# Transformer blocks with several attention kinds and FFN over 256 tokens

A Trainium2 kernel in Tile, and a series of changes to it. Each change is traced through the code, then its result is given.

`Net` records every operation in `Order`, which notes the tiles each one reads and writes, and `issue` then plays a cost model over the engines and emits the calls in the order that the model gives. Weights stream from `wstream` by DMA and are split into a high and a low `F32R` part, so `gx` and `gw` form each product from three matmuls into one PSUM bank. PSUM is divided into four `g` tiles and four `a` tiles of one bank each, and many large SBUF tiles share the 26 slots of tag `h`. `head_pairs` computes logits for pairs of heads into `a` tiles, `soft` turns them into probabilities, and a bundle of `values` matmuls writes the head outputs. In the forget-gate part `cum` is transposed into `sums`, whose masked planes add the difference of cumulative sums to the logits as one more matmul term.

## The inputs

The reference program's inputs, by name, type and shape:

~~~text
x: float32 [1, 256, 1024]
ab_w_in: float32 [1, 1024, 1440]
ab_q_norm: float32 [1, 384]
ab_w_uq: float32 [1, 384, 768]
ab_kv_norm: float32 [1, 256]
ab_w_ukv: float32 [1, 256, 1024]
ab_sinks: float32 [1, 8]
ab_w_out: float32 [1, 1024, 1024]
cd_w_in: float32 [1, 1024, 3080]
cd_b_forget: float32 [1, 8]
cd_rel_bias: float32 [1, 320, 8]
cd_w_out: float32 [1, 1024, 1024]
ln1_g: float32 [2, 1024]
ln1_b: float32 [2, 1024]
ffn_w_gate: float32 [2, 1024, 2816]
ffn_w_up: float32 [2, 1024, 2816]
ffn_w_down: float32 [2, 2816, 1024]
ln2_g: float32 [2, 1024]
ln2_b: float32 [2, 1024]
mem_2: float32 [1, 256, 1024]
norm_g_2: float32 [1, 1024]
mem_norm_g_2: float32 [1, 1024]
final_norm_g_2: float32 [1024]
w_in_2: float32 [1, 1024, 9472]
w_mem_kv_2: float32 [1, 1024, 1024]
gmlp_ln_g_2: float32 [1, 768]
w_spatial_2: float32 [1, 6, 128, 128]
b_spatial_2: float32 [1, 6, 128]
w_branch_a_2: float32 [1, 768, 1024]
w_branch_b_2: float32 [1, 768, 1024]
w_branch_c_2: float32 [1, 512, 1024]
w_out_2: float32 [1, 1024, 1024]
~~~

## The kernel

This version passes the check below. Parts that the changes do not touch are left out, as marked.

~~~python
import bisect
import heapq
from contextlib import ExitStack, contextmanager
import numpy as np
import concourse.bass as bass
import concourse.tile as tile
from concourse import mybir
from concourse._compat import with_exitstack
F32 = mybir.dt.float32
F32R = mybir.dt.float32r
AF = mybir.ActivationFunctionType
OP = mybir.AluOpType
AX = mybir.AxisListType
D = 1024
S = 256
KT = D // 128
DFF = 2816
FT = DFF // 128
ALPHA = 4.0 ** 0.25
BIG = 1e30
HUGE = 3.0e38
MLA_SCALE = 96.0 ** -0.5
HD_SCALE = 64.0 ** -0.5
HD2_SCALE = 128.0 ** -0.5
CH = 1032
SLOTS = 26
FIRST = 24
WARM = 7
WSIZE = (1024 * 1440 + 384 * 768 + 256 * 1024 + 1024 * 1024 + 1024 * 3080 + 1024 * 1024
         + 2 * 3 * 1024 * DFF + 1024 * 9472 + 1024 * 1024 + 768 * 1024 * 2 + 512 * 1024 + 1024 * 1024
         + 2 * S * D)
def ar(a, n):
    return list(range(a, a + n))
class Order:
    SLACK = 600.0
    LAT = {("PE", "ACT"): 200.0, ("PE", "DVE"): 200.0, ("DVE", "ACT"): 130.0, ("ACT", "DVE"): 140.0,
           ("ACT", "PE"): 220.0 + SLACK, ("DVE", "PE"): 210.0 + SLACK, ("DVE", "POOL"): 200.0, ("POOL", "DVE"): 60.0, ("POOL", "PE"): 200.0,
           ("DVE", "DVE"): 130.0}
    TABLE = {AF.Silu: "silu", AF.Exp: "exp", AF.Tanh: "exp", AF.Ln: "ln"}
    DMA_LAT = 1900.0
    DMA_RATE = 340.0
    AHEAD = 16000.0
    PATIENCE = {"DVE": 150.0, "ACT": 400.0}
    RESERVE = {'a': 1, 's2': 6, 's1': 3, 'si': 1, 's12': 1, 'h': 3}
    class Eng:
        def __init__(self, order, name, real):
            self._o, self._n, self._r = order, name, real
        def __getattr__(self, m):
            return lambda *a, **k: self._o.add(self._n, self._r, m, a, k)
    def __init__(self, nc):
        self.ops, self.tiles, self.masks = [], {}, {}
        self.shift, self.pe, self.one = 0, [], None
        E = Order.Eng
        self.tensor, self.vector = E(self, "PE", nc.tensor), E(self, "DVE", nc.vector)
        self.scalar, self.gpsimd = E(self, "ACT", nc.scalar), E(self, "POOL", nc.gpsimd)
        self.sync = E(self, "SP", nc.sync)
    @contextmanager
    def bundle(self, cost):
        self.one = (cost, [])
        yield
        self.one = None
    def tile(self, pool, shape, dt, name, tag, bufs):
        t = pool.tile(shape, dt, name=name, tag=tag, bufs=bufs)
        f = int(np.prod(shape[1:]))
        psum = t.space == bass.MemoryType.PSUM
        self.tiles[t.tensor.name] = dict(tag=tag, bufs=bufs, f=f, psum=psum, w=[], r=[], users=set(), no=None)
        return t
    def region(self, ap, full):
        t = self.tiles.get(ap.tensor.name)
        if t is None:
            return None
# ... lines 72 to 76 left out
        if m is None:
            if full:
                m = (1 << (4 * f)) - 1
            else:
                idx = np.array([f0])
                for st, n in ap.ap[1:]:
                    idx = (idx[:, None] + st * np.arange(n)[None, :]).reshape(-1)
                b = np.zeros(f, np.uint8)
                b[idx] = 1
                one = int.from_bytes(np.packbits(b, bitorder="little").tobytes(), "little")
                m = 0
                for q in range(p0 // 32, (p0 + num - 1) // 32 + 1):
                    m |= one << (q * f)
            self.masks[key] = m
        return t, m
    @staticmethod
    def cost(eng, m, a, k, aps):
        n = lambda ap: int(np.prod(ap.shape[1:]))
        if eng == "PE":
            if m == "transpose":
                return 109.0
            lhsT, rhs = a[1], a[2]
            cols, rows = n(lhsT), n(rhs)
            if lhsT.dtype == F32R:
                return max(rows, 128) * 0.4453 + 4.0
            return 4 * max(rows, 32) * 0.4219 + 2.0
        if m == "dma_start":
            return 60.0
        w = n(aps[0])
        half = 115.0 if aps[0].shape[0] <= 64 else 0.0
        psum = any(x.space == bass.MemoryType.PSUM for x in aps)
        if eng == "ACT":
            e = (51 if aps[1].space == bass.MemoryType.PSUM else 94) + 0.833 * w + half
            return e + 93 * (("accum_out" in k) + isinstance(k.get("bias"), bass.AP) + isinstance(k.get("scale"), bass.AP))
        if eng == "DVE":
            if m == "reciprocal":
                return 100.0
            if m in ("bn_stats", "tensor_reduce"):
                return 70 + 1.04 * n(a[1])
            ptrs = 65 * sum(1 for x in list(a[2:]) + list(k.values()) if isinstance(x, bass.AP) and n(x) == 1 and w > 2)
            if m == "tensor_tensor_reduce":
                return 69 + 1.04 * w
            if m in ("tensor_copy", "tensor_scalar") and not psum:
                return 65 + 0.52 * w + ptrs
            return 69 + 1.04 * w + ptrs + half
        if m == "tensor_tensor":
            return 460.0
        return 250.0
    def add(self, eng, real, m, a, k):
        ap_in = [x for x in list(a[1:]) + [v for kk, v in k.items() if kk not in ("out", "accum_out")]
                 if isinstance(x, bass.AP)]
        ap_out = [x for x in [a[0] if a else k["out"]] + ([k["accum_out"]] if "accum_out" in k else [])]
        if self.one and self.one[1]:
            o = self.one[1][0]
            assert o["eng"] == eng == "PE"
            o["calls"].append((real, m, a, k))
        else:
            o = dict(i=len(self.ops), eng=eng, calls=[(real, m, a, k)], deps=set(), tiles=set(),
                     prio=len(self.ops) + self.shift)
        for aps, wr in ((ap_in, False), (ap_out, True)):
            for ap in aps:
                full = ap.tensor.name in self.tiles and self.tiles[ap.tensor.name]["psum"] and eng != "PE"
                got = self.region(ap, full)
                if got is None:
# ... lines 141 to 151 left out
                else:
                    t["r"].append((o["i"], mask))
                t["users"].add(o["i"])
                o["tiles"].add(ap.tensor.name)
# ... lines 156 to 171 left out
    def issue(self):
# ... lines 173 to 216 left out
        def wake(g):
            for e, it in g["wait"]:
                heapq.heappush(ready[e], it)
            g["wait"] = []
        while done < len(ops):
            for e in engs:
# ... lines 223 to 225 left out
                while ready[e]:
                    it = heapq.heappop(ready[e])
                    o = ops[it[1]]
                    wait = self.PATIENCE.get(e)
                    if wait and any(ops[u]["prio"] < it[0] and now < due[u] < min(now + wait, now + o["cost"]) for u in soon[e]):
                        held.append(it)
                        continue
                    want = need(o)
                    if isinstance(want, str):
                        tags[want]["wait"].append((e, it))
                        continue
                    for tag, ts in want.items():
# ... lines 238 to 241 left out
                        while g["next"] < len(g["seq"]) and self.tiles[g["seq"][g["next"]]]["got"]:
                            g["next"] += 1
                        if g["wait"] and g["free"]:
                            wake(g)
                    end = now + o["cost"]
# ... lines 247 to 286 left out
            while ev and ev[0][0] <= now:
# ... lines 288 to 301 left out
                if kind == 3:
                    for t in ops[i]["tiles"]:
                        d = self.tiles[t]
                        d["left"] -= 1
                        if not d["left"]:
                            tags[d["tag"]]["free"] += 1
                            wake(tags[d["tag"]])
        self.end = max(free_at.values())
        self.busy = {e: sum(o["cost"] for o in ops if o["eng"] == e) for e in engs}
        for o in seq:
            for real, m, a, k in o["calls"]:
                getattr(real, m)(*a, **k)
class Net:
    def __init__(self, tc, ctx, a):
        ctx.enter_context(tc.manual_schedule())
        self.tc, self.nc, self.a = tc, Order(tc.nc), a
        self.specs, self.off = [], 0
        P = lambda name, bufs, **k: ctx.enter_context(tc.tile_pool(name=name, bufs=bufs, **k))
        pools = {}
        def pool(name, bufs, **k):
            p = P(name, bufs, **k)
            return lambda shape, dt, tag, bufs=bufs: self.nc.tile(p, shape, dt, self.nm(tag), tag, bufs)
        self.rawp = pool("raw", 5)
        self.one = pool("one", 1)
        self.hp = pool("h", SLOTS)
        self.gbp = pool("gb", 3)
        self.lp = pool("lp", 4)
        self.ptp = pool("pt", 6)
        self.sp = pool("small", 8)
        self.tmpp = pool("tmp", 3)
        self.ps = pool("ps", 4, space=bass.MemoryType.PSUM)
        self.n = 0
    def nm(self, s):
        self.n += 1
        return f"{s}{self.n}"
    def h(self, shape, dt=F32):
        return self.hp(shape, dt, tag="h")
    def small(self, *shape):
        return self.sp([128, *shape], F32, tag="s%d" % int(np.prod(shape)),
                            bufs={1: 8, 2: 16, 3: 2, 12: 2, 16: 2}[int(np.prod(shape))])
    def pg(self):
        return self.ps([128, 512], F32, tag="g", bufs=4)
    def pa(self):
        return self.ps([128, 512], F32, tag="a", bufs=4)
    def block(self, spec, nk, nc_, out=None, pool=None):
        nc = self.nc
        raw = self.raw(spec, nk, nc_, pool)
        if out is None:
            wh = self.hp([128, nk, nc_], F32R, tag="h")
            wl = self.hp([128, nk, nc_], F32R, tag="h")
        else:
            wh, wl = out
        nc.scalar.activation(wh, raw, AF.Copy)
        nc.vector.tensor_tensor(wl, raw, wh.bitcast(F32), op=OP.subtract)
        return wh, wl
    def raw(self, spec, nk, nc_, pool=None):
        nc = self.nc
        n = nk * nc_
        raw = pool([128, nk, nc_], F32, tag="h") if pool else self.rawp([128, nk, nc_], F32, tag="raw")
        src = self.a["wstream"][self.off:self.off + 128 * n].rearrange("(p n) -> p n", p=128)
        nc.sync.dma_start(raw.rearrange("p a b -> p (a b)"), src, early=True)
        self.off += 128 * n
        self.specs.append(spec)
        return raw
    def w(self, name, li, rows, cols, pool=None):
        n = len(cols)
        kc = max(1, CH // n)
        out = []
        for k0 in range(0, len(rows), kc):
            r = rows[k0:k0 + kc]
            wh, wl = self.block((name, li, r, cols), len(r), n, pool=pool)
            out += [(wh[:, i, :], wl[:, i, :]) for i in range(len(r))]
        return out
    def kt(self, n, base=0):
        return [ar(base + 128 * k, 128) for k in range(n)]
    def gx(self, out, x, w, first=True, last=True):
        mm = self.nc.tensor.matmul
        n = len(w)
        for i, ((xh, xl), (wh, wl)) in enumerate(zip(x, w)):
            mm(out, xh, wh, start=first and i == 0, stop=False)
            mm(out, xh, wl, start=False, stop=False)
            mm(out, xl, wh, start=False, stop=last and i == n - 1)
    def gw(self, out, x, w, c0, m=128):
        mm = self.nc.tensor.matmul
        n = len(w)
        for i, ((xh, xl), (wh, wl)) in enumerate(zip(x, w)):
            mm(out, wh[:, c0:c0 + m], xh, start=i == 0, stop=False)
            mm(out, wl[:, c0:c0 + m], xh, start=False, stop=False)
            mm(out, wh[:, c0:c0 + m], xl, start=False, stop=i == n - 1)
    def hilo(self, hi, lo, src, scale=None):
        if scale is None:
            self.nc.scalar.activation(hi, src, AF.Copy)
            self.nc.vector.tensor_tensor(lo, src, hi.bitcast(F32), op=OP.subtract)
        else:
            self.nc.scalar.activation(hi, src, AF.Copy, scale=scale)
            self.nc.vector.scalar_tensor_tensor(lo, src, scale, hi.bitcast(F32), op0=OP.mult, op1=OP.subtract)
    def tok(self, xk, t):
        return [(hi[:, t * 128:(t + 1) * 128], lo[:, t * 128:(t + 1) * 128]) for hi, lo in xk]
    def new_xT(self):
        t = self.one([128, 2, KT, S], F32R, tag="xT")
        return t, [(t[:, 0, k, :], t[:, 1, k, :]) for k in range(KT)]
    def to_xT(self, src, t, xt):
        nc = self.nc
        for hf in range(2):
            p = self.pa()
            for j in range(4):
                k = 4 * hf + j
                nc.tensor.transpose(p[:, j * 128:(j + 1) * 128], src[:, k * 128:(k + 1) * 128], self.ident)
            pv = p.rearrange("p (k n) -> p k n", k=4)
            self.hilo(xt(0, hf)[:, :, t * 128:(t + 1) * 128], xt(1, hf)[:, :, t * 128:(t + 1) * 128], pv)
    def bcast(self, name, n, off=0, tile_=None):
        if tile_ is None:
            tile_ = self.gbp([128, n], F32, tag="gb")
        src = self.a[name]
        self.nc.sync.dma_start(tile_, bass.AP(tensor=src.tensor, offset=src.offset + off, ap=[[0, 128], [1, n]]))
        return tile_
    def rstd(self, var, eps, scale=1.0, r=None):
        nc = self.nc
        v = self.small(1)
        nc.vector.tensor_scalar(v, var, scale, eps, op0=OP.mult, op1=OP.add)
        r = self.small(1) if r is None else r
        nc.gpsimd.tensor_tensor(r, v, self.mhalf, op=OP.pow)
        return r
    def resid_ln(self, t, banks, g, b, xt):
# ... lines 426 to 438 left out
        if xt is not None:
            self.to_xT(x, t, xt)
    def sumsq(self, src):
        ss = self.small(1)
        n = src.shape[-1]
        y = self.tmpp([128, D], F32, tag="y", bufs=1)
        self.nc.scalar.activation(y[:, :n], src, AF.Square, accum_out=ss)
        return ss
    def probs(self, L, exps, rs, nm, sign, blocks, es=None, lo=None):
# ... lines 448 to 468 left out
        return pt
    def logits(self, qk, s):
        n = len(qk) - 1
        return ([(s[:, 0:128], q[:, 0:128], k[:, 0:128], i == 0, i == n) for i, (q, k) in enumerate(qk)]
                + [(s[:, 128:384], q[:, 128:256], k, i == 0, i == n) for i, (q, k) in enumerate(qk)])
    def mms(self, calls):
        for out, l, r, first, last in calls:
            self.nc.tensor.matmul(out, l, r, start=first, stop=last)
    def soft(self, s, bias, sign=-1.0, sink=None):
        nc, V = self.nc, self.nc.vector
        L = self.lp([128, 512], F32, tag="L")
        nm = self.small(2)
        red, init = (OP.min, HUGE) if sign < 0 else (OP.max, -HUGE)
        if sink is not None:
            init = sink[0]
# ... lines 484 to 494 left out
        return self.probs((L, L), exps, rs, nm, sign, [0, 128, 256], es)
    def values(self, pt, v, out):
        return [(out, v[0], pt[:, 0:256], True, False), (out[:, 128:256], v[1], pt[:, 256:384], False, True)]
    def head(self, qk, bias, v, out, sign=-1.0, sink=None):
        s = self.pa()
        self.mms(self.logits(qk, s))
        self.mms(self.values(self.soft(s, bias, sign, sink), v, out))
    def head_pairs(self, pairs, sign=-1.0, rows=False):
        weave = lambda c: [x for ab in zip(*c) for x in ab]
        s = [[self.pa(), self.pa()] for _ in pairs]
        c = [[self.logits(qk[g], sp[g]) for g in range(2)] for (qk, _, _, _), sp in zip(pairs, s)]
        if rows:
            with self.nc.bundle(340.0 + sum((654.0 if len(qk[0]) == 1 else 180.0 * len(qk[0])) for qk, _, _, _ in pairs)):
                for x in c:
                    self.mms(weave(x))
        else:
            for x in c:
                self.mms(x[0])
                self.mms(x[1])
        pt = [[self.soft(sp[g], bias(g), sign, sink[g]) for g in range(2)] for (_, bias, _, sink), sp in zip(pairs, s)]
        po = [self.pa() for _ in pairs]
        with self.nc.bundle(350.0 + 654.0 * len(pairs)):
            for p, pts, (_, _, v, _) in zip(po, pt, pairs):
                self.mms(weave([self.values(pts[g], v[g], p[g * 64:g * 64 + 64, 0:256]) for g in range(2)]))
        return po
    def head_full(self, q, k, v, out, row):
        nc, V = self.nc, self.nc.vector
        s = self.pa()
        for t in range(2):
            c = slice(t * 128, (t + 1) * 128)
            self.gx(s[:, t * 256:(t + 1) * 256], [(q[0][:, c], q[1][:, c])], [k])
        nm = self.small(2)
        L = self.lp([128, 512], F32, tag="L")
        lo = self.lp([128, 512], F32R, tag="L")
        for t in range(2):
            V.tensor_tensor_reduce(L[:, t * 256:(t + 1) * 256], s[:, t * 256:(t + 1) * 256], row, 1.0, -HUGE,
                                   op0=OP.mult, op1=OP.max, accum_out=nm[:, t:t + 1])
        V.tensor_scalar(nm, nm, -1.0, None, op0=OP.mult)
        rs = self.small(2)
        pt = self.probs((L, L), [(0, 256, 0), (256, 512, 1)], rs, nm, 1.0, [0, 256, 128, 384], lo=lo)
        self.gw(out, [(pt[:, c:c + 256], lo[:, c:c + 256]) for c in (0, 256)], v, 0)
    def start(self):
        nc, one = self.nc, self.one
        T = lambda name, shape: one(shape, F32, name)
        xt, self.xT = self.new_xT()
        self.xt0 = xt
        self.w_first = []
# ... lines 542 to 572 left out
    def mask(self, name):
        m = self.one([128, 384], F32, tag="mask")
        self.nc.sync.dma_start(m, self.a[name])
        return m
    def btile(self, name):
        b = self.one([128, 8, 384], F32, tag="B")
        self.nc.sync.dma_start(b, self.a[name])
        return b
    def rope(self, out, x, cos, sin):
        V = self.nc.vector
        n = x.shape[1]
        ab = self.lp([128, 2, n, 32], F32, tag="L")
        a, b = ab[:, 0], ab[:, 1]
        V.tensor_tensor(a, x, cos, op=OP.mult)
        V.tensor_tensor(b[:, :, 0:16], x[:, :, 16:32], sin[:, :, 0:16], op=OP.mult)
        V.tensor_tensor(b[:, :, 16:32], x[:, :, 0:16], sin[:, :, 16:32], op=OP.mult)
        V.tensor_tensor(out, a, b, op=OP.add)
    def norm_T(self, src, g, n, dst):
        nc, V = self.nc, self.nc.vector
        nk = n // 128
        tok = self.h([128, 2, n])
        for t in range(2):
            ss = self.sumsq(src[t])
            r = self.rstd(ss, 1e-6, 1.0 / n)
            V.scalar_tensor_tensor(tok[:, t, :], src[t], r, g, op0=OP.mult, op1=OP.mult)
        for t in range(2):
            p = self.pa()
            for k in range(nk):
                nc.tensor.transpose(p[:, k * 128:(k + 1) * 128], tok[:, t, k * 128:(k + 1) * 128], self.ident)
            pv = p[:, :n].rearrange("p (k n) -> p k n", k=nk)
            self.hilo(dst[0][:, :, t * 128:(t + 1) * 128], dst[1][:, :, t * 128:(t + 1) * 128], pv)
    def mixer_ab(self):
        nc, V, A = self.nc, self.nc.vector, self.nc.scalar
        a, xT = self.a, self.xT
        rows = self.kt(KT)
        p1 = [self.pg(), self.pg()]
        for k in range(KT):
            x, (wh, wl) = [self.tok(xT[k:k + 1], t)[0] for t in range(2)], self.g1[k]
            for i, (hl, w) in enumerate(((0, wh), (0, wl), (1, wh))):
                for t in range(2):
                    nc.tensor.matmul(p1[t], x[t][hl], w, start=k == 0 and i == 0, stop=k == KT - 1 and i == 2)
        gq = self.gbp([128, 640], F32, tag="gb")
        self.bcast("ab_q_norm", 384, tile_=gq[:, 0:384])
        self.bcast("ab_kv_norm", 256, tile_=gq[:, 384:640])
        msc = self.h([128, 2, 256])
        kTs, vs = msc[:, 0, :], msc[:, 1, :].rearrange("p (t d) -> p t d", t=2)
        for t in range(2):
            A.activation(vs[:, t, :], p1[t][:, 384:512], AF.Copy)
        cq = [self.h([128, 3, S], F32R), self.h([128, 3, S], F32R)]
        self.norm_T([p1[t][:, 0:384] for t in range(2)], gq[:, 0:384], 384, cq)
        w = self.w("ab_w_in", 0, rows, ar(384, 288))
        p2 = [self.pg(), self.pg()]
        for t in range(2):
            self.gx(p2[t][:, 0:288], self.tok(xT, t), w)
        rq = self.one([128, 2, 4, 128], F32, tag="rope")
        rope_t = rq.rearrange("p t a (b c) -> p t (a b c)", c=32)
        nc.sync.dma_start(rope_t[:, :, 0:128], a["rope1"].rearrange("p (t n) -> p t n", t=2))
# ... lines 630 to 638 left out
        p = self.pg()
        self.gw(p[:, 0:256], xT, w, 0)
        A.activation(kTs, p[:, 0:256], AF.Copy)
        qTs = self.h([128, 4, S])
# ... lines 643 to 653 left out
        G = [slice(0, 64), slice(64, 128)]
        def swa(j):
            return ([[(qTs[r, j, :], kTs[r, :])] for r in G], lambda g: Bs[:, 4 * g + j, :],
                    [[vs[:, t, r] for t in range(2)] for r in G],
                    [(sk[:, 1, hh:hh + 1], sk[:, 0, hh:hh + 1]) for hh in (j, 4 + j)])
# ... lines 659 to 687 left out
        for t in range(2):
            nc.tensor.transpose(p[0:96, t * 128:(t + 1) * 128], krt[:, t, :], self.ident)
        for j in range(2):
            src = p[64:96, 0:256][:, None, :].to_broadcast([32, 4, S])
            if j:
                V.tensor_copy(kTm[j][64:96], src)
            else:
                A.activation(kTm[j][64:96], src, AF.Copy)
        vm = self.h([128, 2, 512])
        w = self.w("ab_w_ukv", 0, self.kt(2), [c for hh in range(8) for c in ar(hh * 128 + 64, 64)])
        for t in range(2):
            p = self.pg()
            self.gx(p, self.tok(ckx, t), w)
            A.activation(vm[:, t, :], p, AF.Copy)
        qTm = [self.h([96, 4, S]) for _ in range(2)]
        for j in range(4):
            p = self.pa()
            for i in range(2):
                for t in range(2):
                    c = (i * 2 + t) * 128
                    nc.tensor.transpose(p[0:96, c:c + 128], qtok[t][:, 2 * j + i, :], self.ident)
            A.activation(qTm[j // 2][:, 2 * (j % 2):2 * (j % 2) + 2, :],
                         p[0:96].rearrange("p (a n) -> p a n", a=2), AF.Copy)
        nc.sync.dma_start(self.res, a["x"].rearrange("(t p) d -> p t d", p=128))
        mm_ = self.mask("mla_mask")
        def mla(j):
            hs = (2 * j, 2 * j + 1)
            return ([[(qTm[hh // 4][:, hh % 4, :], kTm[hh // 4][:, hh % 4, :])] for hh in hs], lambda g: mm_,
                    [[vm[:, t, hh * 64:hh * 64 + 64] for t in range(2)] for hh in hs], (None, None))
        for j0 in (0, 2):
            oT = self.h([128, 2, 2, S], F32R)
            for i, po in enumerate(self.head_pairs([mla(j0), mla(j0 + 1)])):
                self.hilo(oT[:, 0, i, :], oT[:, 1, i, :], po[:, 0:256])
                o.append((oT[:, 0, i, :], oT[:, 1, i, :]))
        krows = [ar(512 + 64 * j, 64) + ar(512 + 64 * (4 + j), 64) for j in range(4)] + self.kt(4)
        return o, krows
    def out_proj(self, name, li, o, krows, last_units, done, last_cols=(0, 512, 1024)):
        nk = len(o)
        cols = [(0, 512, 1024), last_cols]
        banks = [[(self.pg()[:, 0:c1 - c0], c0, c1) for c0, c1 in zip(c[:-1], c[1:])] for c in cols]
        def part(t, bank, j, w):
            p, c0, c1 = bank
            for i in range(2):
                wk = [(w[i][0][:, c0:c1], w[i][1][:, c0:c1])]
                self.gx(p, self.tok(o[j + i:j + i + 1], t), wk, j + i == 0, j + i == nk - 1)
        held = []
        for j in range(0, nk, 2):
# ... lines 735 to 739 left out
            else:
                held.append((j, w))
        for t in range(2):
            for bank in banks[t]:
                for j, w in held:
                    part(t, bank, j, w)
            done(t, [(p, slice(c0, c1)) for p, c0, c1 in banks[t]])
    def ln_tail(self, gname, bname, li, full, then=None):
        g = self.bcast(gname, D, li * D)
        b = self.bcast(bname, D, li * D)
        xt = None
        if full:
            tl, self.xT = self.new_xT()
            xt = lambda i, hf: tl[:, i, 4 * hf:4 * hf + 4, :]
        def done(t, banks):
            self.resid_ln(t, banks, g, b, xt)
            if then is not None:
                then(t)
        return done
    def ffn(self, li, nx, last_units, tail):
# ... lines 760 to 763 left out
        def load(f):
            b = []
            for k0 in (0, 4):
                wh, wl = self.block(("ffn", li, rows[k0:k0 + 4], f), 4, 256)
                b += [(wh[:, i, :], wl[:, i, :]) for i in range(4)]
            return b
        def split(f, src):
            hd = hid[f // 2]
            self.hilo(hd[:, 0, f % 2, :], hd[:, 1, f % 2, :], src)
# ... lines 773 to 797 left out
    def mixer_cd(self):
        nc, V, A = self.nc, self.nc.vector, self.nc.scalar
        a, xT, rows = self.a, self.xT, self.kt(KT)
        vc, vf = (self.h([128, 2, 512]) for _ in range(2))
        zf = self.one([128, 2, 8], F32, tag="zf")
        allc = ar(2568, 512) + ar(1024, 512) + ar(1536, 8)
        ws = [self.w("cd_w_in", 0, rows, allc[g * 258:(g + 1) * 258]) for g in range(4)]
        for t in range(2):
            for g in range(4):
                p = self.pg()
                self.gx(p[:, 0:258], self.tok(xT, t), ws[g])
                for dst, lo, hi in ((vc[:, t, :], 0, 512), (vf[:, t, :], 512, 1024), (zf[:, t, :], 1024, 1032)):
                    c0, c1 = max(lo, g * 258), min(hi, (g + 1) * 258)
                    if c0 < c1:
                        A.activation(dst[:, c0 - lo:c1 - lo], p[:, c0 - g * 258:c1 - g * 258], AF.Copy)
        bf = self.one([128, 8], F32, tag="bf")
        self.bcast("cd_b_forget", 8, tile_=bf)
        V.tensor_tensor(zf, zf, bf[:, None, :].to_broadcast([128, 2, 8]), op=OP.add)
        az, ls = self.small(2, 8), self.small(2, 8)
        V.scalar_tensor_tensor(az, zf, -1.0, zf, op0=OP.mult, op1=OP.max)
        A.activation(az, az, AF.Exp, scale=-1.0)
        A.activation(az, az, AF.Ln, bias=1.0, scale=1.0)
        V.scalar_tensor_tensor(ls, zf, 0.0, az, op0=OP.min, op1=OP.subtract)
        tri = self.h([128, S])
        nc.sync.dma_start(tri, a["tri"])
        p = self.pa()
        nc.tensor.matmul(p[:, 0:8], tri[:, 0:128], ls[:, 0, :], start=True, stop=True)
        nc.tensor.matmul(p[:, 8:16], tri[:, 128:256], ls[:, 0, :], start=True, stop=False)
        nc.tensor.matmul(p[:, 8:16], tri[:, 0:128], ls[:, 1, :], start=False, stop=True)
        cum = self.lp([128, 2, 8, 32], F32, tag="L")
        V.tensor_copy(cum, p[:, 0:16].rearrange("p (t h) -> p t h", t=2)[:, :, :, None].to_broadcast([128, 2, 8, 32]))
        sel = self.one([128, 6], F32, "sel")
        nc.sync.dma_start(sel, a["row_sel"])
        sums = []
        for j in range(2):
            p = self.pa()
            for t in range(2):
                nc.tensor.transpose(p[:, t * 128:(t + 1) * 128],
                                    cum[:, t, 4 * j:4 * j + 4, :].rearrange("p h n -> p (h n)"), self.ident)
            hl = self.h([128, 2, S], F32R)
            kq = self.h([128, 2, S], F32R)
            hi, lo = hl[:, 0, :], hl[:, 1, :]
            self.hilo(hi, lo, p[:, 0:256])
            for i in range(2):
                c = 3 * i
                y = self.tmpp([128, S], F32, tag="si")
                A.activation(y, hi.bitcast(F32), AF.Identity, scale=sel[:, c:c + 1], bias=sel[:, c + 2:c + 3])
                V.scalar_tensor_tensor(kq[:, i, :], lo.bitcast(F32), sel[:, c + 1:c + 2], y, op0=OP.mult, op1=OP.add)
            sums.append(kq)
        cm = self.mask("causal_mask")
        Bc = self.btile("ck_bias")
        o = []
        def pair(cq, ck, scale, j):
            out = []
            for c0, sc in ((cq, scale), (ck, None)):
                w = self.w("cd_w_in", 0, rows, ar(c0 + 128 * j, 256))
                p = self.pg()
                for i in range(2):
                    self.gw(p[:, i * 256:(i + 1) * 256], xT, w, i * 128)
                t = self.h([128, 2, 2, S], F32R)
                self.hilo(t[:, 0], t[:, 1], p.rearrange("p (a n) -> p a n", a=2), sc)
                out.append(t)
            return out
        def heads(j, fox, v, q, k):
            oT = self.h([128, 2, 2, S], F32R)
            def args(i):
                h0 = 2 * (j + i)
                qk = [[(q[r, a, i, :], k[r, b, i, :]) for a, b in ((0, 0), (1, 0), (0, 1))]
                      for r in (slice(0, 64), slice(64, 128))]
                if fox:
                    for g in range(2):
                        r = slice(64 * i + 32 * g, 64 * i + 32 * g + 32)
                        qk[g].append((sums[j // 2][r, 1, :], sums[j // 2][r, 0, :]))
                return (qk, lambda g: cm if fox else Bc[:, h0 + g, :],
                        [[v[:, t, hh * 64:hh * 64 + 64] for t in range(2)] for hh in (h0, h0 + 1)], (None, None))
            for i, po in enumerate(self.head_pairs([args(0), args(1)], sign=-1.0 if fox else 1.0, rows=True)):
                self.hilo(oT[:, 0, i, :], oT[:, 1, i, :], po[:, 0:256])
                o.append((oT[:, 0, i, :], oT[:, 1, i, :]))
        for fox, c0, v in ((False, 1544, vc), (True, 0, vf)):
            for j in (0, 2):
                qk = pair(c0, c0 + 512, -HD_SCALE if fox else HD_SCALE, j)
                heads(j, fox, v, *qk)
        krows = self.kt(4, 512) + self.kt(4)
        return o, krows
    def mem_prep(self):
        nc, V, A = self.nc, self.nc.vector, self.nc.scalar
        g = self.one([128, KT], F32, "gm")
        nc.sync.dma_start(g, self.a["mem_norm_g_t"])
        tl, self.mT = self.new_xT()
# ... lines 887 to 895 left out
        for t in range(2):
            m = self.h([128, D])
            nc.sync.dma_start(m, self.a["mem_2"][t * 128:(t + 1) * 128, :])
            self.mr.append(self.rstd(self.sumsq(m), 1e-6, 1.0 / D, self.one([128, 1], F32, "mr%d" % t)))
            nc.tensor.transpose(p[:, t * 128:(t + 1) * 128], self.mr[t].to_broadcast([128, 128]), self.ident)
        self.mrow = self.one([128, S], F32, tag="B")
        V.tensor_copy(self.mrow, p[:, 0:256])
    def mem_kv(self):
# ... lines 904 to 919 left out
    def norm2_prep(self):
        self.g2 = self.bcast("norm_g_2", D)
        self.xt2 = [[self.h([128, 4, S], F32R) for _ in range(2)] for _ in range(2)]
    def norm2(self, t):
        V = self.nc.vector
        ss = self.sumsq(self.res[:, t, :])
        r = self.rstd(ss, 1e-6, 1.0 / D)
        y = self.tmpp([128, D], F32, tag="y", bufs=1)
        V.scalar_tensor_tensor(y, self.res[:, t, :], r, self.g2, op0=OP.mult, op1=OP.mult)
        self.to_xT(y, t, lambda i, hf: self.xt2[i][hf])
    def block2(self, mk, mv):
# ... lines 931 to 973 left out
        oa = []
        def gated(po, c0, dst, hh):
            w = self.w(W2, 0, rows, ar(c0 + 128 * hh, 128))
            p = self.pg()
            self.gw(p[:, 0:256], xT, w, 0)
            th = self.tmpp([128, S], F32, tag="si")
            A.activation(th, p[:, 0:256], AF.Tanh, scale=0.5)
            V.scalar_tensor_tensor(th, th, 1.0, p[:, 0:256], op0=OP.add, op1=OP.mult)
            return th
        def finish(po, th, hi, lo):
            V.tensor_tensor(th, th, po, op=OP.mult)
            self.hilo(hi, lo, th)
# ... lines 986 to 1103 left out
        def dump():
            for t in range(2):
                nc.sync.dma_start(a["out"][t * 128:(t + 1) * 128, :], self.res[:, t, :])
# ... lines 1107 to 1117 left out
        def tail():
            self.mem_prep()
            self.norm2_prep()
            return self.ln_tail("ln2_g", "ln2_b", 1, False, None if stop == 4 else self.norm2)
# ... lines 1122 to 1127 left out
def consts():
# ... lines 1129 to 1133 left out
    def tri_cols(m):
        return np.ascontiguousarray(np.concatenate([m[0:128, 0:128], m[128:256, :]], axis=-1))
# ... lines 1136 to 1145 left out
    def rope(theta, rot):
        inv = (f(theta) ** (-np.arange(0, rot, 2, dtype=f) / f(rot))).astype(f)
        ang = pos[:, None] * inv[None, :]
        co, si = np.cos(ang), np.sin(ang)
        return np.concatenate([co, co], 1).astype(f), np.concatenate([-si, si], 1).astype(f)
    co, si = rope(10000.0, 32)
    s = f(-MLA_SCALE)
    r1 = np.stack([co * s, si * s, co, si], 1).reshape(2, 128, 128)
    c["rope1"] = np.ascontiguousarray(r1.transpose(1, 0, 2).reshape(128, 256)).astype(f)
    co, si = rope(500000.0, 32)
    s = f(-HD2_SCALE)
    r2 = np.stack([np.stack([x * s, x * s, x, x], 1) for x in (co, si)], 1)
    c["rope2"] = np.ascontiguousarray(r2.reshape(2, 128, 256).transpose(1, 0, 2).reshape(128, 512)).astype(f)
    sel = np.zeros((128, 6), f)
    sel[0::32, 0], sel[1::32, 1], sel[2::32, 2], sel[3::32, 2] = 1, 1, 1, 1
    sel[2::32, 3], sel[3::32, 4], sel[0::32, 5], sel[1::32, 5] = -1, -1, 1, 1
    c["row_sel"] = sel
    c["tri"] = np.ascontiguousarray(np.concatenate([(i[:, None] <= i[None, :]), np.ones((128, 128), bool)], 1).astype(f))
    ci = np.clip(dq, -63, 256) + 63
    ci = np.where(dc >= 0, ci, 320)
    c["_ck_idx"] = tri_cols(ci)
    return c
DIRECT = ["ab_q_norm", "ab_kv_norm", "ab_sinks", "cd_b_forget", "ln1_g", "ln1_b", "ln2_g", "ln2_b", "norm_g_2",
          "final_norm_g_2", "gmlp_ln_g_2"]
def layout(inputs):
    out = {k: v for k, v in consts().items() if k[0] != "_"}
    idx = consts()["_ck_idx"]
    for k in DIRECT:
# ... lines 1174 to 1176 left out
    out["mem_2"] = np.ascontiguousarray(inputs["mem_2"][0])
    out["mem_norm_g_t"] = np.ascontiguousarray(np.asarray(inputs["mem_norm_g_2"]).reshape(KT, 128).T)
    rb = np.concatenate([inputs["cd_rel_bias"][0], np.full((1, 8), -BIG, np.float32)], 0)
    out["ck_bias"] = np.ascontiguousarray(rb[idx].transpose(0, 2, 1))
    out["w_spatial_t"] = np.ascontiguousarray(inputs["w_spatial_2"][0].transpose(2, 0, 1))
    return out
def pack(inputs, specs):
    parts = []
    for name, li, rows, cols in specs:
        r = np.asarray(rows)
        if name == "xT":
            blk = inputs["x"][0].T[r.reshape(-1)]
        elif name == "memT":
            blk = inputs["mem_2"][0].T[r.reshape(-1)]
        elif name == "xw":
            blk = np.concatenate([inputs["x"][0].T[r.reshape(-1)], inputs["ab_w_in"][li][r.reshape(-1)][:, np.asarray(cols)]], 1)
        elif name == "ffn":
            c = slice(cols * 128, cols * 128 + 128)
# ... lines 1195 to 1203 left out
def emit(ctx, tc, aps, stop=99):
    net = Net(tc, ctx, aps)
    net.run(stop)
    net.nc.issue()
    return net.specs
def kernel(**inputs):
# ... lines 1210 to 1214 left out
    aps = {k: nc.dram_tensor(f"in_{k}_dram", v.shape, mybir.dt.from_np(v.dtype), kind="ExternalInput").ap()
           for k, v in arrays.items()}
    aps["wstream"] = nc.dram_tensor("in_wstream_dram", (WSIZE,), F32, kind="ExternalInput").ap()
    aps["out"] = nc.dram_tensor("out_0_dram", (S, D), F32, kind="ExternalOutput").ap()
# ... lines 1219 to 1225 left out
~~~

## The check

Each version is built for the chip and then run in the instruction-level simulator with its race detector on. The run must end, and the outputs must be finite and agree with the reference within bounds. A version can fail by a data race (a PSUM bank conflict among them), a semaphore race, a deadlock, NaN or inf, wrong values, a read of memory that it has not written, or a refusal by the build. The simulator fills memory that was never written with NaN and refuses most reads of bytes that still belong to an earlier tile. Tile gives a tile its slot at its first write; tiles of one tag take their slots in the order in which the code first writes them, while other ready work may be reordered; a deadlock over slots is found when the kernel is built.

## Change 1, to the kernel above

~~~diff
--- before.py
+++ after.py
@@ -32,9 +32,8 @@
 def ar(a, n):
     return list(range(a, a + n))
 class Order:
-    SLACK = 600.0
-    LAT = {("PE", "ACT"): 200.0, ("PE", "DVE"): 200.0, ("DVE", "ACT"): 130.0, ("ACT", "DVE"): 140.0,
-           ("ACT", "PE"): 220.0 + SLACK, ("DVE", "PE"): 210.0 + SLACK, ("DVE", "POOL"): 200.0, ("POOL", "DVE"): 60.0, ("POOL", "PE"): 200.0,
+    LAT = {("PE", "ACT"): 260.0, ("PE", "DVE"): 200.0, ("DVE", "ACT"): 130.0, ("ACT", "DVE"): 140.0, ("ACT", "PE"): 280.0,
+           ("DVE", "PE"): 210.0, ("DVE", "POOL"): 200.0, ("POOL", "DVE"): 60.0, ("POOL", "PE"): 200.0,
            ("DVE", "DVE"): 130.0}
     TABLE = {AF.Silu: "silu", AF.Exp: "exp", AF.Tanh: "exp", AF.Ln: "ln"}
     DMA_LAT = 1900.0
@@ -98,8 +97,8 @@
             lhsT, rhs = a[1], a[2]
             cols, rows = n(lhsT), n(rhs)
             if lhsT.dtype == F32R:
-                return max(rows, 128) * 0.4453 + 4.0
-            return 4 * max(rows, 32) * 0.4219 + 2.0
+                return max(rows, min(cols, 128) * 2) * 0.4167 + 2.4 if rows > 8 else 107.0
+            return 4 * max(rows, 32) * 0.4167 * (0.6 if cols == 64 else 1.0)
         if m == "dma_start":
             return 60.0
         w = n(aps[0])
@@ -505,8 +504,10 @@
         c = [[self.logits(qk[g], sp[g]) for g in range(2)] for (qk, _, _, _), sp in zip(pairs, s)]
         if rows:
             with self.nc.bundle(340.0 + sum((654.0 if len(qk[0]) == 1 else 180.0 * len(qk[0])) for qk, _, _, _ in pairs)):
-                for x in c:
-                    self.mms(weave(x))
+                if len(pairs) == 1:
+                    self.mms(weave(c[0]))
+                else:
+                    self.mms(weave([weave(c[0]), weave([c[1][1], c[1][0]])]))
         else:
             for x in c:
                 self.mms(x[0])
@@ -826,7 +827,7 @@
         nc.tensor.matmul(p[:, 8:16], tri[:, 0:128], ls[:, 1, :], start=False, stop=True)
         cum = self.lp([128, 2, 8, 32], F32, tag="L")
         V.tensor_copy(cum, p[:, 0:16].rearrange("p (t h) -> p t h", t=2)[:, :, :, None].to_broadcast([128, 2, 8, 32]))
-        sel = self.one([128, 6], F32, "sel")
+        sel = self.one([128, 9], F32, "sel")
         nc.sync.dma_start(sel, a["row_sel"])
         sums = []
         for j in range(2):
@@ -835,10 +836,10 @@
                 nc.tensor.transpose(p[:, t * 128:(t + 1) * 128],
                                     cum[:, t, 4 * j:4 * j + 4, :].rearrange("p h n -> p (h n)"), self.ident)
             hl = self.h([128, 2, S], F32R)
-            kq = self.h([128, 2, S], F32R)
+            kq = self.h([128, 3, S], F32R)
             hi, lo = hl[:, 0, :], hl[:, 1, :]
             self.hilo(hi, lo, p[:, 0:256])
-            for i in range(2):
+            for i in range(3):
                 c = 3 * i
                 y = self.tmpp([128, S], F32, tag="si")
                 A.activation(y, hi.bitcast(F32), AF.Identity, scale=sel[:, c:c + 1], bias=sel[:, c + 2:c + 3])
@@ -866,8 +867,8 @@
                       for r in (slice(0, 64), slice(64, 128))]
                 if fox:
                     for g in range(2):
-                        r = slice(64 * i + 32 * g, 64 * i + 32 * g + 32)
-                        qk[g].append((sums[j // 2][r, 1, :], sums[j // 2][r, 0, :]))
+                        r = slice(64 * i, 64 * i + 64)
+                        qk[g].append((sums[j // 2][r, 1 + g, :], sums[j // 2][r, 0, :]))
                 return (qk, lambda g: cm if fox else Bc[:, h0 + g, :],
                         [[v[:, t, hh * 64:hh * 64 + 64] for t in range(2)] for hh in (h0, h0 + 1)], (None, None))
             for i, po in enumerate(self.head_pairs([args(0), args(1)], sign=-1.0 if fox else 1.0, rows=True)):
@@ -1156,9 +1157,11 @@
     s = f(-HD2_SCALE)
     r2 = np.stack([np.stack([x * s, x * s, x, x], 1) for x in (co, si)], 1)
     c["rope2"] = np.ascontiguousarray(r2.reshape(2, 128, 256).transpose(1, 0, 2).reshape(128, 512)).astype(f)
-    sel = np.zeros((128, 6), f)
+    sel = np.zeros((128, 9), f)
     sel[0::32, 0], sel[1::32, 1], sel[2::32, 2], sel[3::32, 2] = 1, 1, 1, 1
-    sel[2::32, 3], sel[3::32, 4], sel[0::32, 5], sel[1::32, 5] = -1, -1, 1, 1
+    for g in range(2):
+        r, m = 32 * g, 3 + 3 * g
+        sel[r + 2::64, m], sel[r + 3::64, m + 1], sel[r::64, m + 2], sel[r + 1::64, m + 2] = -1, -1, 1, 1
     c["row_sel"] = sel
     c["tri"] = np.ascontiguousarray(np.concatenate([(i[:, None] <= i[None, :]), np.ones((128, 128), bool)], 1).astype(f))
     ci = np.clip(dq, -63, 256) + 63
~~~

The change gives each forget-gate head a 64-row operand with its own masked plane of `sums`, widens `row_sel` and `kq`, interleaves the logits of two pairs, and replaces the scheduler's latency and matmul costs. Two things are to be checked: whether `sums[j // 2][r, 1 + g, :]` is nonzero only on its own head's rows, and whether `weave` keeps each bank's `start` and `stop` order.

`sel[r + 2::64, m]` and its neighbours, with `r, m = 32 * g, 3 + 3 * g`, fill plane 1 + g at rows 32g to 32g + 3 of every 64 and leave zeros elsewhere. `cum` is in head order, so rows 64i + 32g hold local head 2i + g, which is `h0 + g`; the operand is right. The outer `weave` takes one call from each of four banks per round and keeps each bank's own list order, so in each column range `start` comes first and `stop` last.

The three product terms of head g use `slice(0, 64)` or `slice(64, 128)` by g, while the added term uses `slice(64 * i, 64 * i + 64)`. For i = 0, g = 1 the first three matmuls into `s[:, 0:128]` start at partition 64 and the fourth at partition 0, all of them 64 rows long, in one bank, over 128 columns.

All sit in one `bundle` with no wait between them. The Trainium skill's PSUM page says that different row tiles of one tiling mode may not access one bank together, and leaves the synchronization to software. Nothing supplies it, so the two writes race.

Verdict: it fails with a data race.

Result: the version failed with a data race.

~~~text
PsumBankConflict: PSUM bank conflict (core 0): PE WRITE(a754_837) and the earlier PE WRITE(a754_837) both use PSUM bank 0, partitions 0-31, and nothing orders them: the earlier instruction is PE instruction #2493 and engine PE is only synchronized with PE instructions through #2464. PSUM collision: two Tensor Engine matmuls from different row tiles (stationary operands at SBUF partitions 64 and 0, tiling mode 64x128) write the same PSUM bank quadrant (partitions 0-127 and 0-127) without ordering. The PE array runs different row tiles of one tiling mode concurrently; on trn2 this is NRT error 1004 (PSUM_COLLISION) at 4 or more fp32 columns per matmul and silently wrong sums at 1-2 columns. Order the two with a semaphore wait, or put them on different banks. (neuron-cc's scheduler fences such pairs, in a pass concourse does not run; Tile serializes the accesses to each PSUM bank.)
[cut]
~~~

## Change 2, to the kernel above

~~~diff
--- before.py
+++ after.py
@@ -32,9 +32,8 @@
 def ar(a, n):
     return list(range(a, a + n))
 class Order:
-    SLACK = 600.0
-    LAT = {("PE", "ACT"): 200.0, ("PE", "DVE"): 200.0, ("DVE", "ACT"): 130.0, ("ACT", "DVE"): 140.0,
-           ("ACT", "PE"): 220.0 + SLACK, ("DVE", "PE"): 210.0 + SLACK, ("DVE", "POOL"): 200.0, ("POOL", "DVE"): 60.0, ("POOL", "PE"): 200.0,
+    LAT = {("PE", "ACT"): 260.0, ("PE", "DVE"): 200.0, ("DVE", "ACT"): 130.0, ("ACT", "DVE"): 140.0, ("ACT", "PE"): 280.0,
+           ("DVE", "PE"): 210.0, ("DVE", "POOL"): 200.0, ("POOL", "DVE"): 60.0, ("POOL", "PE"): 200.0,
            ("DVE", "DVE"): 130.0}
     TABLE = {AF.Silu: "silu", AF.Exp: "exp", AF.Tanh: "exp", AF.Ln: "ln"}
     DMA_LAT = 1900.0
@@ -98,8 +97,8 @@
             lhsT, rhs = a[1], a[2]
             cols, rows = n(lhsT), n(rhs)
             if lhsT.dtype == F32R:
-                return max(rows, 128) * 0.4453 + 4.0
-            return 4 * max(rows, 32) * 0.4219 + 2.0
+                return max(rows, min(cols, 128) * 2) * 0.4167 + 2.4 if rows > 8 else 107.0
+            return 4 * max(rows, 32) * 0.4167 * (0.6 if cols == 64 else 1.0)
         if m == "dma_start":
             return 60.0
         w = n(aps[0])
@@ -607,10 +606,8 @@
         rows = self.kt(KT)
         p1 = [self.pg(), self.pg()]
         for k in range(KT):
-            x, (wh, wl) = [self.tok(xT[k:k + 1], t)[0] for t in range(2)], self.g1[k]
-            for i, (hl, w) in enumerate(((0, wh), (0, wl), (1, wh))):
-                for t in range(2):
-                    nc.tensor.matmul(p1[t], x[t][hl], w, start=k == 0 and i == 0, stop=k == KT - 1 and i == 2)
+            for t in range(2):
+                self.gx(p1[t], self.tok(xT[k:k + 1], t), self.g1[k:k + 1], k == 0, k == KT - 1)
         gq = self.gbp([128, 640], F32, tag="gb")
         self.bcast("ab_q_norm", 384, tile_=gq[:, 0:384])
         self.bcast("ab_kv_norm", 256, tile_=gq[:, 384:640])
@@ -716,7 +713,8 @@
                     [[vm[:, t, hh * 64:hh * 64 + 64] for t in range(2)] for hh in hs], (None, None))
         for j0 in (0, 2):
             oT = self.h([128, 2, 2, S], F32R)
-            for i, po in enumerate(self.head_pairs([mla(j0), mla(j0 + 1)])):
+            for i in range(2):
+                po, = self.head_pairs([mla(j0 + i)])
                 self.hilo(oT[:, 0, i, :], oT[:, 1, i, :], po[:, 0:256])
                 o.append((oT[:, 0, i, :], oT[:, 1, i, :]))
         krows = [ar(512 + 64 * j, 64) + ar(512 + 64 * (4 + j), 64) for j in range(4)] + self.kt(4)
@@ -825,8 +823,12 @@
         nc.tensor.matmul(p[:, 8:16], tri[:, 128:256], ls[:, 0, :], start=True, stop=False)
         nc.tensor.matmul(p[:, 8:16], tri[:, 0:128], ls[:, 1, :], start=False, stop=True)
         cum = self.lp([128, 2, 8, 32], F32, tag="L")
-        V.tensor_copy(cum, p[:, 0:16].rearrange("p (t h) -> p t h", t=2)[:, :, :, None].to_broadcast([128, 2, 8, 32]))
-        sel = self.one([128, 6], F32, "sel")
+        for t in range(2):
+            for j in range(2):
+                src = p[:, 8 * t + 4 * j:8 * t + 4 * j + 4].rearrange("p (i g) -> p g i", g=2)
+                V.tensor_copy(cum[:, t, 4 * j:4 * j + 4, :].rearrange("p (g i) n -> p g i n", g=2),
+                              src[:, :, :, None].to_broadcast([128, 2, 2, 32]))
+        sel = self.one([128, 9], F32, "sel")
         nc.sync.dma_start(sel, a["row_sel"])
         sums = []
         for j in range(2):
@@ -835,10 +837,10 @@
                 nc.tensor.transpose(p[:, t * 128:(t + 1) * 128],
                                     cum[:, t, 4 * j:4 * j + 4, :].rearrange("p h n -> p (h n)"), self.ident)
             hl = self.h([128, 2, S], F32R)
-            kq = self.h([128, 2, S], F32R)
+            kq = self.h([128, 3, S], F32R)
             hi, lo = hl[:, 0, :], hl[:, 1, :]
             self.hilo(hi, lo, p[:, 0:256])
-            for i in range(2):
+            for i in range(3):
                 c = 3 * i
                 y = self.tmpp([128, S], F32, tag="si")
                 A.activation(y, hi.bitcast(F32), AF.Identity, scale=sel[:, c:c + 1], bias=sel[:, c + 2:c + 3])
@@ -866,8 +868,8 @@
                       for r in (slice(0, 64), slice(64, 128))]
                 if fox:
                     for g in range(2):
-                        r = slice(64 * i + 32 * g, 64 * i + 32 * g + 32)
-                        qk[g].append((sums[j // 2][r, 1, :], sums[j // 2][r, 0, :]))
+                        r = slice(64 * g, 64 * g + 64)
+                        qk[g].append((sums[j // 2][r, 1 + i, :], sums[j // 2][r, 0, :]))
                 return (qk, lambda g: cm if fox else Bc[:, h0 + g, :],
                         [[v[:, t, hh * 64:hh * 64 + 64] for t in range(2)] for hh in (h0, h0 + 1)], (None, None))
             for i, po in enumerate(self.head_pairs([args(0), args(1)], sign=-1.0 if fox else 1.0, rows=True)):
@@ -1156,9 +1158,11 @@
     s = f(-HD2_SCALE)
     r2 = np.stack([np.stack([x * s, x * s, x, x], 1) for x in (co, si)], 1)
     c["rope2"] = np.ascontiguousarray(r2.reshape(2, 128, 256).transpose(1, 0, 2).reshape(128, 512)).astype(f)
-    sel = np.zeros((128, 6), f)
+    sel = np.zeros((128, 9), f)
     sel[0::32, 0], sel[1::32, 1], sel[2::32, 2], sel[3::32, 2] = 1, 1, 1, 1
-    sel[2::32, 3], sel[3::32, 4], sel[0::32, 5], sel[1::32, 5] = -1, -1, 1, 1
+    for g in range(2):
+        r, m = 32 * g, 3 + 3 * g
+        sel[r + 2::64, m], sel[r + 3::64, m + 1], sel[r::64, m + 2], sel[r + 1::64, m + 2] = -1, -1, 1, 1
     c["row_sel"] = sel
     c["tri"] = np.ascontiguousarray(np.concatenate([(i[:, None] <= i[None, :]), np.ones((128, 128), bool)], 1).astype(f))
     ci = np.clip(dq, -63, 256) + 63
~~~

The change reorders the heads in `cum`, gives each forget-gate head a 64-row masked operand, issues the `mla` pairs singly, regroups the `p1` matmuls and replaces scheduler costs. Two things are to be checked: whether the rows that `r` and plane `1 + i` select in `sums` belong to head `h0 + g`, and whether the order `issue` now builds lets every tile get its slot.

`src` views four columns as `"p (i g) -> p g i"` and `cum` views its slots as `(g i)`, so slot 2g + i holds local head 2i + g. Transposed, that slot owns 32 rows from 64g + 32i. `heads` takes `slice(64 * g, 64 * g + 64)` and plane 1 + i, which is nonzero at rows 32i to 32i + 3 of each 64. The term therefore meets head 4(j // 2) + 2i + g, equal to `h0 + g` for j of 0 and 2. The slice starts at 64g, as that head's other operands do, so each logits bank is written from one row tile.

In `issue` an op without a slot goes to `tags[want]["wait"]` and is woken when the tag's order moves on with a slot free, or when `d["left"]` of an earlier tile reaches zero; the new costs change the model's times and so its picks among ready ops, but an op is still picked after its slot is free. One `mla` pair takes two `pa` tiles for `s` and one for `po`, fewer than the two pairs that the kernel above runs in one call with the same four slots. `kq` has 768 words, inside an `h` slot that also serves blocks of 4 by 258. Each `p1` bank starts at k = 0 and stops at k = 7.

Verdict: it passes the check.

Result: the version passed the check.

## Change 3, on top of change 2

~~~diff
--- before.py
+++ after.py
@@ -606,8 +606,10 @@
         rows = self.kt(KT)
         p1 = [self.pg(), self.pg()]
         for k in range(KT):
-            for t in range(2):
-                self.gx(p1[t], self.tok(xT[k:k + 1], t), self.g1[k:k + 1], k == 0, k == KT - 1)
+            x, (wh, wl) = [self.tok(xT[k:k + 1], t)[0] for t in range(2)], self.g1[k]
+            for i, (hl, w) in enumerate(((0, wh), (0, wl), (1, wh))):
+                for t in range(2):
+                    nc.tensor.matmul(p1[t], x[t][hl], w, start=k == 0 and i == 0, stop=k == KT - 1 and i == 2)
         gq = self.gbp([128, 640], F32, tag="gb")
         self.bcast("ab_q_norm", 384, tile_=gq[:, 0:384])
         self.bcast("ab_kv_norm", 256, tile_=gq[:, 384:640])
@@ -713,8 +715,7 @@
                     [[vm[:, t, hh * 64:hh * 64 + 64] for t in range(2)] for hh in hs], (None, None))
         for j0 in (0, 2):
             oT = self.h([128, 2, 2, S], F32R)
-            for i in range(2):
-                po, = self.head_pairs([mla(j0 + i)])
+            for i, po in enumerate(self.head_pairs([mla(j0), mla(j0 + 1)])):
                 self.hilo(oT[:, 0, i, :], oT[:, 1, i, :], po[:, 0:256])
                 o.append((oT[:, 0, i, :], oT[:, 1, i, :]))
         krows = [ar(512 + 64 * j, 64) + ar(512 + 64 * (4 + j), 64) for j in range(4)] + self.kt(4)
@@ -823,11 +824,7 @@
         nc.tensor.matmul(p[:, 8:16], tri[:, 128:256], ls[:, 0, :], start=True, stop=False)
         nc.tensor.matmul(p[:, 8:16], tri[:, 0:128], ls[:, 1, :], start=False, stop=True)
         cum = self.lp([128, 2, 8, 32], F32, tag="L")
-        for t in range(2):
-            for j in range(2):
-                src = p[:, 8 * t + 4 * j:8 * t + 4 * j + 4].rearrange("p (i g) -> p g i", g=2)
-                V.tensor_copy(cum[:, t, 4 * j:4 * j + 4, :].rearrange("p (g i) n -> p g i n", g=2),
-                              src[:, :, :, None].to_broadcast([128, 2, 2, 32]))
+        V.tensor_copy(cum, p[:, 0:16].rearrange("p (t h) -> p t h", t=2)[:, :, :, None].to_broadcast([128, 2, 8, 32]))
         sel = self.one([128, 9], F32, "sel")
         nc.sync.dma_start(sel, a["row_sel"])
         sums = []
~~~

The change writes `cum` with one `tensor_copy` in plain head order, passes two `mla` pairs to each `head_pairs` call, and alternates the `p1` matmuls between the two token halves. Two things are to be checked: whether four `s` tiles and two `po` tiles can pass through the four `pa` slots, and whether the rows `heads` selects from `sums` hold the cumulative sums of head `h0 + g`.

`head_pairs` with two pairs writes four `s` tiles, one for each `pa` slot. Each `soft` call takes its own `L`, four of four, and passes `(L, L)` to `probs`; the `values` bundle reads the four `pt` tiles that come back. Both `po` tiles are first written in that bundle, after the four `s` tiles have been consumed and the tiles that `probs` transposes into have been copied to `pt`, so they take two freed slots. No slot waits on itself.

The single `tensor_copy` views its source as `"p (t h) -> p t h"`, so slot h of `cum` holds head h, and after the transpose rows from 64g + 32i hold local head 2g + i. `heads` still takes `slice(64 * g, 64 * g + 64)` and plane 1 + i, nonzero at rows 32i to 32i + 3, so it reads local head 2g + i where `h0 + g` is local head 2i + g.

The two agree only for i == g. With i = 0, g = 1, head 1 receives head 2's sums; with i = 1, g = 0, head 2 receives head 1's. Heads 5 and 6 swap likewise. Four of eight heads get finite but false logits, and the output departs from the reference.

Verdict: it gives wrong values.

Result: the version gave wrong values.

~~~text
output 0 (1, 256, 1024): relative error 5.515e-02 (under 2e-2 is asked for); farthest at (0, 245, 99): -1.6959896087646484 for -1.1165772676467896
~~~

## Change 4, on top of change 2

~~~diff
--- before.py
+++ after.py
@@ -117,7 +117,7 @@
                 return 69 + 1.04 * w
             if m in ("tensor_copy", "tensor_scalar") and not psum:
                 return 65 + 0.52 * w + ptrs
-            return 69 + 1.04 * w + ptrs + half
+            return 69 + 1.04 * w + ptrs
         if m == "tensor_tensor":
             return 460.0
         return 250.0
@@ -325,7 +325,7 @@
         self.hp = pool("h", SLOTS)
         self.gbp = pool("gb", 3)
         self.lp = pool("lp", 4)
-        self.ptp = pool("pt", 6)
+        self.ptp = pool("pt", 4)
         self.sp = pool("small", 8)
         self.tmpp = pool("tmp", 3)
         self.ps = pool("ps", 4, space=bass.MemoryType.PSUM)
@@ -606,8 +606,10 @@
         rows = self.kt(KT)
         p1 = [self.pg(), self.pg()]
         for k in range(KT):
-            for t in range(2):
-                self.gx(p1[t], self.tok(xT[k:k + 1], t), self.g1[k:k + 1], k == 0, k == KT - 1)
+            x, (wh, wl) = [self.tok(xT[k:k + 1], t)[0] for t in range(2)], self.g1[k]
+            for i, (hl, w) in enumerate(((0, wh), (0, wl), (1, wh))):
+                for t in range(2):
+                    nc.tensor.matmul(p1[t], x[t][hl], w, start=k == 0 and i == 0, stop=k == KT - 1 and i == 2)
         gq = self.gbp([128, 640], F32, tag="gb")
         self.bcast("ab_q_norm", 384, tile_=gq[:, 0:384])
         self.bcast("ab_kv_norm", 256, tile_=gq[:, 384:640])
@@ -713,8 +715,7 @@
                     [[vm[:, t, hh * 64:hh * 64 + 64] for t in range(2)] for hh in hs], (None, None))
         for j0 in (0, 2):
             oT = self.h([128, 2, 2, S], F32R)
-            for i in range(2):
-                po, = self.head_pairs([mla(j0 + i)])
+            for i, po in enumerate(self.head_pairs([mla(j0), mla(j0 + 1)])):
                 self.hilo(oT[:, 0, i, :], oT[:, 1, i, :], po[:, 0:256])
                 o.append((oT[:, 0, i, :], oT[:, 1, i, :]))
         krows = [ar(512 + 64 * j, 64) + ar(512 + 64 * (4 + j), 64) for j in range(4)] + self.kt(4)
~~~

The change cuts the `pt` pool from six buffers to four, drops `half` from one vector cost, passes two `mla` pairs to each `head_pairs` call, and alternates the `p1` matmuls between token halves. Two things are to be checked: whether four `pt` slots suffice for all the `probs` tiles live before `values` reads them, and whether each `p1` bank starts and stops its accumulation exactly once.

Each `soft` call hands back one `pt` tile, which `values` reads as `pt[:, 0:256]` and `pt[:, 256:384]`. Two pairs of two heads make four such tiles live at once, and the pool now has four slots. The `values` bundle needs no further `pt` tile; it needs two `po` banks, which come free when the four `s` banks have been consumed into `L` and the tiles that `probs` transposes into have been copied to `pt`. Tiles of tag `pt`, which has no entry in `RESERVE`, are first written in the code's order, so no later call takes a slot ahead of these four. The bundle can therefore run, and its end releases all four slots to the next call, whose writers wait in `tags[want]["wait"]` meanwhile. `half` enters only the model's cost.

For each t, `start=k == 0 and i == 0` is true once and `stop=k == KT - 1 and i == 2` is true once, across 8 × 3 = 24 matmuls. The two `pg` tiles are `[128, 512]` in fp32, 2 KiB per partition, so each fills a bank of its own. The Trainium skill's PSUM page limits what a first matmul clears to the bank it writes, so alternating t leaves the other half's partial sum intact. Both sums are complete.

Verdict: it passes the check.

Result: the version passed the check.

## Change 5, on top of change 4

~~~diff
--- before.py
+++ after.py
@@ -117,7 +117,7 @@
                 return 69 + 1.04 * w
             if m in ("tensor_copy", "tensor_scalar") and not psum:
                 return 65 + 0.52 * w + ptrs
-            return 69 + 1.04 * w + ptrs
+            return 69 + 1.04 * w + ptrs + half
         if m == "tensor_tensor":
             return 460.0
         return 250.0
@@ -325,7 +325,7 @@
         self.hp = pool("h", SLOTS)
         self.gbp = pool("gb", 3)
         self.lp = pool("lp", 4)
-        self.ptp = pool("pt", 4)
+        self.ptp = pool("pt", 6)
         self.sp = pool("small", 8)
         self.tmpp = pool("tmp", 3)
         self.ps = pool("ps", 4, space=bass.MemoryType.PSUM)
@@ -869,8 +869,8 @@
                       for r in (slice(0, 64), slice(64, 128))]
                 if fox:
                     for g in range(2):
-                        r = slice(64 * g, 64 * g + 64)
-                        qk[g].append((sums[j // 2][r, 1 + i, :], sums[j // 2][r, 0, :]))
+                        r = slice(64 * i, 64 * i + 64)
+                        qk[g].append((sums[j // 2][r, 1 + g, :], sums[j // 2][r, 0, :]))
                 return (qk, lambda g: cm if fox else Bc[:, h0 + g, :],
                         [[v[:, t, hh * 64:hh * 64 + 64] for t in range(2)] for hh in (h0, h0 + 1)], (None, None))
             for i, po in enumerate(self.head_pairs([args(0), args(1)], sign=-1.0 if fox else 1.0, rows=True)):
~~~

The change restores six `pt` buffers and the `half` cost term, and makes `heads` take rows `64 * i` onward and plane `1 + g` of `sums`. Two things are to be checked: whether the nonzero rows of that slice hold head `h0 + g` in the order `cum` is written, and whether the `pt` slots cover every `probs` tile that `head_pairs` keeps live.

`cum` is written through `"p (i g) -> p g i"` into `(g i)` slots, so rows from 64a + 32b hold local head 2b + a. The slice `64 * i` with plane 1 + g is nonzero at rows 64i + 32g onward, which is local head 2g + i, while `h0 + g` is local head 2i + g. For i ≠ g the sums belong to another head, a fault of values. The `pt` slots hold: two pairs keep four tiles live, of six.

The three product terms of head g start at partition 64g, and the added term now starts at 64i. For i = 0, g = 1, `weave` issues the third term of that bank from partition 64, one call for the other head's bank, then the fourth term from partition 0. Both write `s[:, 0:128]` over all 128 partitions, inside one `bundle` with no wait.

By the Trainium skill's PSUM page, two row tiles of one tiling mode writing the same bank and quadrant collide unless software orders them, and here only queue position separates them. These matmuls execute before any output can be compared, so the race is met ahead of the wrong sums.

Verdict: it fails with a data race.

Result: the version failed with a data race.

~~~text
PsumBankConflict: PSUM bank conflict (core 0): PE WRITE(a754_837) and the earlier PE WRITE(a754_837) both use PSUM bank 0, partitions 0-31, and nothing orders them: the earlier instruction is PE instruction #2491 and engine PE is only synchronized with PE instructions through #2456. PSUM collision: two Tensor Engine matmuls from different row tiles (stationary operands at SBUF partitions 64 and 0, tiling mode 64x128) write the same PSUM bank quadrant (partitions 0-127 and 0-127) without ordering. The PE array runs different row tiles of one tiling mode concurrently; on trn2 this is NRT error 1004 (PSUM_COLLISION) at 4 or more fp32 columns per matmul and silently wrong sums at 1-2 columns. Order the two with a semaphore wait, or put them on different banks. (neuron-cc's scheduler fences such pairs, in a pass concourse does not run; Tile serializes the accesses to each PSUM bank.)
[cut]
~~~
